# Order of the first two products in the first down period of each group, and of the ScalarE work in the late down periods

A Trainium2 kernel in raw Bass, reviewed for correctness before it was run.

## The reference

~~~python
import math
import jax, jax.numpy as jnp
from jax import lax
import numpy as np
D_MODEL = 1024
BATCH = 1
SEQ = 512
DEPTH = 1
DEC_BATCH = 1
DEC_SEQ = 64
PAST_LEN = 512
CHUNK = 64
HEAD_DIM = 64
A_HEADS = 8
A_KV_HEADS = 2
A_GROUP = A_HEADS // A_KV_HEADS
WINDOW = 128
WIN_CHUNKS = WINDOW // CHUNK
B_HEADS = 4
D_FF = 2816
ROPE_THETA = 10000.0
RMS_EPS = 1e-6
Q_BLOCK = 128
A_Q_COLS = A_HEADS * HEAD_DIM
A_KV_COLS = A_KV_HEADS * HEAD_DIM
B_QK_COLS = 2 * B_HEADS * HEAD_DIM
B_V_COLS = B_HEADS * 2 * HEAD_DIM
IN_COLS = A_Q_COLS + 2 * A_KV_COLS + 2 * B_QK_COLS + B_V_COLS
MIX_WIDTH = A_Q_COLS + B_V_COLS
SCALE = HEAD_DIM ** -0.5
NEG = -1e30
kernel_name = "hybrid_swa_sink_diff_attn_macaron_step"
def rmsnorm(x, g):
    xf = x.astype(jnp.float32)
    y = xf * lax.rsqrt(jnp.mean(xf * xf, axis=-1, keepdims=True) + RMS_EPS)
    return (y * g.astype(jnp.float32)).astype(x.dtype)
def swiglu(x, wg, wu, wd):
    return (jax.nn.silu(x @ wg) * (x @ wu)) @ wd
def rope(x, pos):
    half = HEAD_DIM // 2
    inv = ROPE_THETA ** (-jnp.arange(half, dtype=jnp.float32) / half)
    ang = pos.astype(jnp.float32)[:, None] * inv[None, :]
    cos, sin = jnp.cos(ang)[:, None, :], jnp.sin(ang)[:, None, :]
    xf = x.astype(jnp.float32)
    x1, x2 = xf[..., :half], xf[..., half:]
    return jnp.concatenate([x1 * cos - x2 * sin, x2 * cos + x1 * sin], axis=-1).astype(x.dtype)
def sink_softmax(s, sink):
    m = jnp.maximum(jnp.max(s, axis=-1, keepdims=True), sink)
    p = jnp.exp(s - m)
    return p / (jnp.sum(p, axis=-1, keepdims=True) + jnp.exp(sink - m))
def swa_prompt(q, k, v, sinks):
    b, s = q.shape[:2]
    nc = s // CHUNK
    qc = q.reshape(b, nc, CHUNK, A_KV_HEADS, A_GROUP, HEAD_DIM)
    def band(t):
        tc = t.reshape(b, nc, CHUNK, A_KV_HEADS, HEAD_DIM)
        tp = jnp.pad(tc, ((0, 0), (WIN_CHUNKS, 0), (0, 0), (0, 0), (0, 0)))
        return jnp.concatenate([tp[:, j:j + nc] for j in range(WIN_CHUNKS + 1)], axis=2)
    kb, vb = band(k), band(v)
    key_chunk = jnp.arange(nc)[:, None] - WIN_CHUNKS + jnp.arange(WIN_CHUNKS + 1)[None, :]
    valid = jnp.repeat(key_chunk >= 0, CHUNK, axis=1)
    sc = jnp.einsum('bcqkgd,bcskd->bckgqs', qc, kb, preferred_element_type=jnp.float32) * SCALE
    sc = jnp.where(valid[None, :, None, None, None, :], sc, NEG)
    p = sink_softmax(sc, sinks.astype(jnp.float32).reshape(1, 1, A_KV_HEADS, A_GROUP, 1, 1))
    o = jnp.einsum('bckgqs,bcskd->bcqkgd', p.astype(v.dtype), vb)
    return o.reshape(b, s, A_Q_COLS)
def swa_sample(q, k_all, v_all, sinks):
    b, t = q.shape[:2]
    sc = jnp.einsum('btkgd,bskd->bkgts', q, k_all, preferred_element_type=jnp.float32) * SCALE
    p = sink_softmax(sc, sinks.astype(jnp.float32).reshape(1, A_KV_HEADS, A_GROUP, 1, 1))
    o = jnp.einsum('bkgts,bskd->btkgd', p.astype(v_all.dtype), v_all)
    return o.reshape(b, t, A_Q_COLS)
def diff_weights(sc, lam):
    p = jax.nn.softmax(sc, axis=-1)
    p = p.reshape(p.shape[0], B_HEADS, 2, p.shape[2], p.shape[3])
    return p[:, :, 0] - lam * p[:, :, 1]
def diff_prompt(q, k, v, lam):
    b, s = q.shape[:2]
    nq = s // Q_BLOCK
    qb = q.reshape(b, nq, Q_BLOCK, 2 * B_HEADS, HEAD_DIM).transpose(1, 0, 2, 3, 4)
    key_chunk = jnp.arange(s) // CHUNK
    def one_block(args):
        qblk, i = args
        q_chunk = (i * Q_BLOCK + jnp.arange(Q_BLOCK)) // CHUNK
        sc = jnp.einsum('bqnd,bsnd->bnqs', qblk, k, preferred_element_type=jnp.float32) * SCALE
        sc = jnp.where(key_chunk[None, :] <= q_chunk[:, None], sc, NEG)
        a = diff_weights(sc, lam)
        return jnp.einsum('bhqs,bshe->bqhe', a.astype(v.dtype), v)
    o = lax.map(one_block, (qb, jnp.arange(nq)))
    return o.transpose(1, 0, 2, 3, 4).reshape(b, s, B_HEADS, 2 * HEAD_DIM)
def diff_sample(q, k_all, v_all, lam):
    sc = jnp.einsum('btnd,bsnd->bnts', q, k_all, preferred_element_type=jnp.float32) * SCALE
    a = diff_weights(sc, lam)
    return jnp.einsum('bhts,bshe->bthe', a.astype(v_all.dtype), v_all)
def layer(x, pos, cache, lp, lam_init):
    (g_ffn1, w1g, w1u, w1d, g_mix, w_in, sinks, lq1, lk1, lq2, lk2,
     g_subln, w_out, g_ffn2, w2g, w2u, w2d) = lp
    b, s = x.shape[:2]
    h = x + 0.5 * swiglu(rmsnorm(x, g_ffn1), w1g, w1u, w1d)
    u = rmsnorm(h, g_mix)
    proj = u @ w_in
    cuts = [int(c) for c in np.cumsum([A_Q_COLS, A_KV_COLS, A_KV_COLS, B_QK_COLS, B_QK_COLS])]
    qa, ka, va, qb, kb, vb = jnp.split(proj, cuts, axis=-1)
    qa = rope(qa.reshape(b, s, A_HEADS, HEAD_DIM), pos).reshape(b, s, A_KV_HEADS, A_GROUP, HEAD_DIM)
    ka = rope(ka.reshape(b, s, A_KV_HEADS, HEAD_DIM), pos)
    va = va.reshape(b, s, A_KV_HEADS, HEAD_DIM)
    qb = rope(qb.reshape(b, s, 2 * B_HEADS, HEAD_DIM), pos)
    kb = rope(kb.reshape(b, s, 2 * B_HEADS, HEAD_DIM), pos)
    vb = vb.reshape(b, s, B_HEADS, 2 * HEAD_DIM)
    lq1f, lk1f = lq1.astype(jnp.float32), lk1.astype(jnp.float32)
    lq2f, lk2f = lq2.astype(jnp.float32), lk2.astype(jnp.float32)
    lam = jnp.exp(jnp.sum(lq1f * lk1f)) - jnp.exp(jnp.sum(lq2f * lk2f)) + lam_init
    if cache is None:
        oa = swa_prompt(qa, ka, va, sinks)
        ob = diff_prompt(qb, kb, vb, lam)
        keep = min(WINDOW, s)
        new = (ka[:, s - keep:], va[:, s - keep:], kb, vb)
    else:
        ca_k, ca_v, cb_k, cb_v = cache
        keep = ca_k.shape[1]
        ka_all = jnp.concatenate([ca_k, ka], axis=1)
        va_all = jnp.concatenate([ca_v, va], axis=1)
        oa = swa_sample(qa, ka_all, va_all, sinks)
        ob = diff_sample(qb, jnp.concatenate([cb_k, kb], axis=1), jnp.concatenate([cb_v, vb], axis=1), lam)
        new = (ka_all[:, -keep:], va_all[:, -keep:], kb, vb)
    ob = (rmsnorm(ob, g_subln) * (1.0 - lam_init)).reshape(b, s, B_V_COLS)
    h = h + jnp.concatenate([oa, ob], axis=-1) @ w_out
    h = h + 0.5 * swiglu(rmsnorm(h, g_ffn2), w2g, w2u, w2d)
    return h, new
def setup_inputs(seed: int = 0) -> dict:
    key = jax.random.key(seed)
    ks = jax.random.split(key, 24)
    nrm = jax.random.normal
    a_cache = min(WINDOW, PAST_LEN)
    return {
        "x_prompt": nrm(ks[0], (BATCH, SEQ, D_MODEL), jnp.float32),
        "x_sample": nrm(ks[1], (DEC_BATCH, DEC_SEQ, D_MODEL), jnp.float32),
        "cache_a_k": nrm(ks[2], (DEPTH, DEC_BATCH, a_cache, A_KV_HEADS, HEAD_DIM), jnp.float32),
        "cache_a_v": nrm(ks[3], (DEPTH, DEC_BATCH, a_cache, A_KV_HEADS, HEAD_DIM), jnp.float32),
        "cache_b_k": nrm(ks[4], (DEPTH, DEC_BATCH, PAST_LEN, 2 * B_HEADS, HEAD_DIM), jnp.float32),
        "cache_b_v": nrm(ks[5], (DEPTH, DEC_BATCH, PAST_LEN, B_HEADS, 2 * HEAD_DIM), jnp.float32),
        "ffn1_norm": 1.0 + 0.02 * nrm(ks[6], (DEPTH, D_MODEL), jnp.float32),
        "ffn1_w_gate": nrm(ks[7], (DEPTH, D_MODEL, D_FF), jnp.float32) * D_MODEL ** -0.5,
        "ffn1_w_up": nrm(ks[8], (DEPTH, D_MODEL, D_FF), jnp.float32) * D_MODEL ** -0.5,
        "ffn1_w_down": nrm(ks[9], (DEPTH, D_FF, D_MODEL), jnp.float32) * D_FF ** -0.5,
        "mix_norm": 1.0 + 0.02 * nrm(ks[10], (DEPTH, D_MODEL), jnp.float32),
        "w_in": nrm(ks[11], (DEPTH, D_MODEL, IN_COLS), jnp.float32) * D_MODEL ** -0.5,
        "attn_sinks": 0.5 * nrm(ks[12], (DEPTH, A_HEADS), jnp.float32),
        "lambda_q1": 0.1 * nrm(ks[13], (DEPTH, HEAD_DIM), jnp.float32),
        "lambda_k1": 0.1 * nrm(ks[14], (DEPTH, HEAD_DIM), jnp.float32),
        "lambda_q2": 0.1 * nrm(ks[15], (DEPTH, HEAD_DIM), jnp.float32),
        "lambda_k2": 0.1 * nrm(ks[16], (DEPTH, HEAD_DIM), jnp.float32),
        "subln_norm": 1.0 + 0.02 * nrm(ks[17], (DEPTH, 2 * HEAD_DIM), jnp.float32),
        "w_out": nrm(ks[18], (DEPTH, MIX_WIDTH, D_MODEL), jnp.float32) * MIX_WIDTH ** -0.5,
        "ffn2_norm": 1.0 + 0.02 * nrm(ks[19], (DEPTH, D_MODEL), jnp.float32),
        "ffn2_w_gate": nrm(ks[20], (DEPTH, D_MODEL, D_FF), jnp.float32) * D_MODEL ** -0.5,
        "ffn2_w_up": nrm(ks[21], (DEPTH, D_MODEL, D_FF), jnp.float32) * D_MODEL ** -0.5,
        "ffn2_w_down": nrm(ks[22], (DEPTH, D_FF, D_MODEL), jnp.float32) * D_FF ** -0.5,
        "final_norm": 1.0 + 0.02 * nrm(ks[23], (D_MODEL,), jnp.float32),
    }
def reference(x_prompt, x_sample, cache_a_k, cache_a_v, cache_b_k, cache_b_v,
              ffn1_norm, ffn1_w_gate, ffn1_w_up, ffn1_w_down, mix_norm, w_in, attn_sinks,
              lambda_q1, lambda_k1, lambda_q2, lambda_k2, subln_norm, w_out,
              ffn2_norm, ffn2_w_gate, ffn2_w_up, ffn2_w_down, final_norm):
    past = cache_b_k.shape[2]
    pos_p = jnp.arange(x_prompt.shape[1])
    pos_s = past + jnp.arange(x_sample.shape[1])
    hp, hs = x_prompt, x_sample
    new_p, new_s = [], []
    for l in range(DEPTH):
        lp = (ffn1_norm[l], ffn1_w_gate[l], ffn1_w_up[l], ffn1_w_down[l], mix_norm[l], w_in[l],
              attn_sinks[l], lambda_q1[l], lambda_k1[l], lambda_q2[l], lambda_k2[l], subln_norm[l],
              w_out[l], ffn2_norm[l], ffn2_w_gate[l], ffn2_w_up[l], ffn2_w_down[l])
        lam_init = 0.8 - 0.6 * math.exp(-0.3 * l)
        hp, sp = layer(hp, pos_p, None, lp, lam_init)
        hs, ss = layer(hs, pos_s, (cache_a_k[l], cache_a_v[l], cache_b_k[l], cache_b_v[l]), lp, lam_init)
        new_p.append(sp)
        new_s.append(ss)
    y_prompt = rmsnorm(hp, final_norm)
    y_sample = rmsnorm(hs, final_norm)
    new_a_k_prompt = jnp.stack([t[0] for t in new_p])
    new_a_v_prompt = jnp.stack([t[1] for t in new_p])
    new_b_k_prompt = jnp.stack([t[2] for t in new_p])
    new_b_v_prompt = jnp.stack([t[3] for t in new_p])
    new_a_k_sample = jnp.stack([t[0] for t in new_s])
    new_a_v_sample = jnp.stack([t[1] for t in new_s])
    new_b_k_sample = jnp.stack([t[2] for t in new_s])
    new_b_v_sample = jnp.stack([t[3] for t in new_s])
    return (y_prompt, y_sample, new_a_k_prompt, new_a_v_prompt, new_b_k_prompt, new_b_v_prompt,
            new_a_k_sample, new_a_v_sample, new_b_k_sample, new_b_v_sample)
_drawn_inputs = setup_inputs
def setup_inputs(seed=0):
    import zlib
    import numpy as np
    out = dict(_drawn_inputs(seed))
    spreads = {}
    factors = {'ffn1_norm': 5.35,
     'mix_norm': 2.901,
     'attn_sinks': 64.0,
     'lambda_k1': 3.125,
     'lambda_k2': 2.813,
     'subln_norm': 40.203,
     'ffn2_norm': 23.699,
     'final_norm': 24.406,
     'cache_b_k': 8.0,
     'cache_b_v': 8.0}
    for name, (base, spread) in spreads.items():
        noise = np.random.default_rng([zlib.crc32(name.encode()), seed]).standard_normal(out[name].shape)
        drawn = base * np.exp(spread * noise) if base else spread * noise
        out[name] = __import__('jax').numpy.asarray(drawn.astype(out[name].dtype))
    for name, factor in factors.items():
        out[name] = (out[name] * factor).astype(out[name].dtype)
    return out
~~~

## The kernel before

This version passed the check below.

Parts that the change does not touch are left out, as marked.

~~~python
import concourse.bass as bass
import numpy as np
from concourse import mybir
from contextlib import ExitStack
FP32 = mybir.dt.float32
FP32R = mybir.dt.float32r
ALU = mybir.AluOpType
ACT = mybir.ActivationFunctionType
AX = mybir.AxisListType
P = 128
D_MODEL, D_FF = 1024, 2816
SEQ, DEC = 512, 64
TOK = SEQ + DEC
HALF = TOK // 2
HALF_TILES = -(-HALF // 128)
CHUNK, HEAD = 64, 64
PAST, A_PAST = 512, 128
KD = D_MODEL // P
KF = D_FF // P
PLAIN = 5
PAIRED = 8
TAIL_FROM = 2 * PAIRED
TAIL = KF - TAIL_FROM
KH = KD // 2
PAIRS = 4
B_HEADS = 4
SEQ_TILES = SEQ // P
TOK_TILES = SEQ_TILES + 1
V_COLS = 640
V_HALF = V_COLS // 2
V_K = KD // 2
RAW_SLOTS, BIG_SLOTS = 3, 2
RAW_SMALL, RAW_BIG = 1280, 1536
RAW_WIDTH = 4608
PART = KH * P
PARTS = 7
H_TILES = PAIRED // 2 * PARTS // 2
X_AT = H_TILES - KD
EPS = 1e-6
NEG = -1e30
SCALE = HEAD ** -0.5
LAM_INIT = 0.2
BANK = 512
TILES = ["ka", "qa0", "qa1", "qa2", "qa3"] + [f"{n}b{h}" for h in range(B_HEADS) for n in "kq"]
LEAD = 2
FILL_START = (0, 6)
FILL = ((3, 0), (0, 0), (2, 0), (3, 0), (1, 4), (1, 0), (1, 0), (1, 0), (3, 0), (0, 3), (1, 0), (0, 0), (1, 0), (0, 3), (3, 0), (1, 1), (0, 3), (2, 1), (2, 0), (3, 3), (0, 2), (0, 2), (4, 2), (0, 5), (3, 0), (1, 2), (3, 2), (4, 2), (2, 0), (3, 1), (0, 0), (2, 2), (3, 0), (0, 1), (3, 0), (1, 1), (2, 1), (1, 3), (4, 0), (3, 9))
ACT_SPLITS = (5, 0, 4, 0, 0, 0, 2, 1, 3, 0, 3, 0, 7, 2, 0, 7)
DVE_SPLITS = (8, 17, 8, 6, 8, 0, 4, 2, 4, 10, 8, 0, 9, 9, 9, 21)
ACT_ROOTS = (1, 0, 0, 0)
DVE_ROOTS = (1, 1, 1, 0)
ROOT_ROUNDS = (1, 1, 1, 6)
HEAD_ROUNDS = (2, 4, 3, 7)
EARLY_FIRST = 2
SCORES_FIRST = (2, 5, 8, 12, 15, 16, 17, 18, 19, 21, 24, 29, 31)
V_BLOCKS = 4
ACT_LATE = (2, 5, 6, 11, 14, 16, 18, 26, 29, 32, 33)
PERIODS = [("st", f) for f in range(PLAIN, PAIRED + 1)] + [("sd", 0, e) for e in range(KH)]
PERIODS += [("st", f) for f in range(PAIRED + 1, TAIL_FROM + 1)] + [("sd", 1, e) for e in range(KH)]
PERIODS += [("st", f) for f in range(TAIL_FROM + 1, KF)] + [("sd", 2, e) for e in range(KH - 1)]
N_PERIODS = len(PERIODS)
PERIOD_AT = {k: p for p, k in enumerate(PERIODS)}
BRIDGE = PERIOD_AT[("sd", 2, 0)]
SDS = sum(k[0] == "sd" for k in PERIODS)
ORDER = [KD - 2] + list(range(KD - 2)) + [KD - 1]
FINISHED = {BRIDGE: (0,), BRIDGE + 1: (1, 2), BRIDGE + 2: (3, 4)}
DOWN_SPLIT = 4
LATE = 2048
def k_tiles(p):
    return TAIL // 2 if p >= BRIDGE else KH
def period_key(ffn, p):
    return (PERIODS[p][0], ffn, *PERIODS[p][1:])
FIRST_TILES = 2
FIRST_BLOCKS = [("qk", b) for b in range(FIRST_TILES)] + [("v", c) for c in range(V_BLOCKS)]
# ... lines 75 to 120 left out
LOAD, GROUP, UNIT, LANDING, ROOM = make_counts()
# ... lines 122 to 125 left out
H_EVENTS = [("B", 1), ("A", 1), ("A", 3), ("B", 3)]
H_EVENTS += [(e, f) for f in range(PLAIN, KF - 1, 2) for e in "BA"]
H_EVENTS += [("E", KF - 2), ("B", KF - 1), ("A", KF - 1)]
def h_count(ffn, e, f):
    return len(H_EVENTS) * ffn + H_EVENTS.index((e, f)) + 1
B11, B21, B22, Q5, Q7, Q6, Q4 = 4, 5, 6, 0, 1, 2, 3
def pair_slot(f, slot):
    if f < TAIL_FROM:
        return PARTS * (f % PAIRED // 2) + slot
    return (PARTS + 1) * ((f - TAIL_FROM) // 2) + slot + (slot >= B21)
SPLIT_X, SPLIT_Y, SPLIT_Z = 0, 2176, 1024
SPLIT_LAST = 2560
GENERIC = FIRST_BLOCKS + [("qk", b) for b in range(FIRST_TILES, len(TILES))]
GENERIC += [(half, p) for half in ("oa", "ob") for p in range(KH)] + [("gu", 1, 0, 0), ("gu", 1, 0, 1), ("gu", 1, 1, 0)]
THREE_FROM = len(FIRST_BLOCKS)
# ... lines 141 to 164 left out
FILLERS = [(b, k) for b in range(len(TILES) + KH) for k in range(KD)]
LAST_FILLER = len(TILES) + KH
OA_FROM, OB_FROM = len(TILES) * KD, len(FILLERS)
# ... lines 168 to 172 left out
WARM_UP = 30
SPREAD_AT = 2
Y_GP = 2
# ... lines 176 to 238 left out
UNITS, ROUNDS, EVENTS = make_schedule()
# ... lines 240 to 279 left out
ACT_EVENTS = with_late_scores(with_roots(with_splits(ACT_SPLITS), ACT_ROOTS), ACT_LATE)
DVE_EVENTS = with_roots(with_splits(DVE_SPLITS), DVE_ROOTS)
# ... lines 282 to 284 left out
def hybrid_step(nc, a, o):
    stack = ExitStack()
    with stack:
        def sb(name, shape, dt=FP32, where=stack):
            return where.enter_context(nc.sbuf_tensor(name, shape, dt))
        def sem(name):
            return stack.enter_context(nc.semaphore(name))
# ... lines 292 to 356 left out
        acc = stack.enter_context(nc.psum_tensor("acc", [P, 8, BANK], FP32))
        NORM_BANK, FINAL_BANK, SPREAD_BANK, COPY_BANK = 6, 0, 2, 4
# ... lines 359 to 444 left out
        T_BANK, O_BANK = 6, 7
        OUT_BANK = (2, 0, 4, 6, 0, 2, 4, 6)
        V_BANK = [2, 3, 0, 4, 5]
        V_SUM_BANK, TOK_SUM_BANK = 4, 2
        A_BANK, B_BANK, C_BANK = (0, 4), (1, 5), (2, 6)
        PRODUCTS = ((A_BANK, 0, B11), (C_BANK, 3, Q5), (A_BANK, 4, Q6), (B_BANK, 1, B21), (A_BANK, 5, Q7),
# ... lines 451 to 480 left out
        def down_src(part):
            return down_raw[part].rearrange("p (s n) -> p s n", n=P)
        def side_of(p):
            return (p + 1) % 2
        def st_count(ffn, f):
# ... lines 486 to 488 left out
        DOWN_BANK = (3, 7)
        def wait_up_free(engine, ffn, f):
            if f % 2:
                engine.wait_ge(h_ready, h_count(ffn, "B", f))
            else:
                engine.wait_ge(h_full, KF * ffn + f + 1)
# ... lines 495 to 533 left out
        def _(sp):
# ... lines 535 to 540 left out
            def load_parts(ffn, p):
                slot = LANDING[period_key(ffn, p)][0] - RAW_SLOTS
                n = width(p)
                sp.dma_start(loaded_sums[slot][:, 0:2 * n], period_weights(ffn, p)[:, 3 * n:5 * n]).then_inc(parts_in[slot], 16)
            def load_down(ffn, d):
                sp.wait_ge(split_ready, ROOM[("dn", ffn, d)])
# ... lines 547 to 549 left out
            def load_ffn(ffn):
# ... lines 551 to 558 left out
                for p in range(N_PERIODS):
# ... lines 560 to 564 left out
                    if p == 1:
                        sp.wait_ge(c_ready, KH * (ffn + 1))
                    if p:
                        load_parts(ffn, p)
# ... lines 569 to 632 left out
            for h in range(B_HEADS):
                sp.wait_ge(k_stored[h], 16)
        @block.tensor
        def _(pe):
            def block_ready(key):
                pe.wait_ge(split_ready, GROUP[key] + 1)
            def feature_products(bank, base, k_in_block, hi, lo, k, first, last, token_halves=(0, 1)):
                col = base + k_in_block * P
                for n, (w_part, x_part) in enumerate(((w_hi, hi), (w_hi, lo), (w_lo, hi))):
                    for t in token_halves:
                        m = nc.tensor.matmul(acc[:, bank + t, 0:HALF], w_part[:, col:col + P],
                                             x_part[:, k, t * HALF:(t + 1) * HALF],
                                             start=first and n == 0, stop=last and n == 2)
                return m
            def token_sums(norm, bank):
                pe.wait_ge(ssq_added, KD * (norm + 1))
                for tt in range(TOK_TILES):
                    n_tok = P if tt < SEQ_TILES else DEC
                    m = nc.tensor.matmul(acc[0:n_tok, bank, tt:tt + 1], ssq[:, tt * P:tt * P + n_tok], ones[:, 0:1],
                                         start=True, stop=True)
                m.then_inc(sum_done, 1)
            def spread_roots(norm, bank):
                pe.wait_ge(diag_ready, norm + 1)
                for t in range(2):
                    m = nc.tensor.matmul(acc[:, bank + t, 0:HALF], ones[:], sq[:, t * HALF:(t + 1) * HALF],
                                         start=True, stop=True)
                m.then_inc(spread, 1)
            def gate_up_block(ffn, f, part, steps=range(KD)):
                key = ("gu", ffn, f, part)
                bank = 4 * (f % 2) + 2 * part
                if steps[0] == 0:
                    block_ready(key)
                    if f >= 2:
                        pe.wait_ge((g_out, u_out)[part], KF * ffn + f - 1)
                    elif ffn and f == 0:
                        pe.wait_ge(res_ready, DOWNS + KD - 3 + part)
                    elif f == 1 and part == 1:
                        pe.wait_ge(r_ready, NORMS_BEFORE[ffn] + 1)
                for k in steps:
                    if f == 0 and part == 0:
                        pe.wait_ge(u_ready, norms_u(2 * ffn) + k + 1)
                    if f == 0 and (part, k) == (1, KD - 2 + (ffn == 0)):
                        token_sums(2 * ffn, NORM_BANK)
                    if f == 1 and part == 0 and k == SPREAD_AT:
                        spread_roots(2 * ffn, NORM_BANK)
                    m = feature_products(bank, split_base(key), k, h_hi, h_lo, X_AT + k, k == 0, k == KD - 1)
                    if f == PLAIN - 1 and part == 1 and k == 0:
                        m.then_inc(x0_free, 1)
                if steps[-1] == KD - 1:
                    m.then_inc(block_used, 1)
            def wait_period_banks(ffn, p, n):
                if n not in (P1, P5, P2):
                    return
                if p < 2:
                    pe.wait_ge(u_out, KF * ffn + PLAIN + p - 1)
                    return
                former = PERIODS[p - 2]
                if former[0] == "st":
                    if n == P1:
                        pe.wait_ge(c21_out, st_count(ffn, former[1]) + 1)
                    else:
                        pe.wait_ge(g_out, KF * ffn + former[1] + 1)
                else:
                    pe.wait_ge(d_second if n == P1 else d_first, sd_count(ffn, *former[1:]) + 1)
            def period_products(ffn, p):
                key = period_key(ffn, p)
                group, snaps = GROUP[key], 4 * (N_PERIODS * ffn + p)
                for n, (banks, c, slot) in enumerate(PRODUCTS):
                    pe.wait_ge(split_ready, group + {P1: 1, P5: 2, P6: 3, P2: 1, P7: 2, P3: 3, P4: 4}[n])
                    wait_period_banks(ffn, p, n)
                    if n in (P6, P7, P3, P4):
                        pe.wait_ge(snapped, snaps + {P6: 1, P3: 2, P7: 3, P4: 4}[n])
                    for k in range(k_tiles(p)):
                        if p == 0:
                            pe.wait_ge(c_ready, KH * ffn + k + 1)
                        elif key[0] == "sd" and key[3] == 0:
                            f = PAIRED * key[2] + 2 * k + 1
                            if f == KF - 1:
                                if n in (P1, P5):
                                    pe.wait_ge(h_ready, h_count(ffn, *(("E", f - 1) if n == P1 else ("A", f))))
                            elif n == P1:
                                pe.wait_ge(h_ready, max(h_count(ffn, "A", f), h_count(ffn, "B", f)))
                        if key[0] == "st":
                            x_hi, x_lo = c_hi[:, k, c, :], c_lo[:, k, c, :]
                        else:
                            at = pair_slot(PAIRED * key[2] + 2 * k, slot)
                            x_hi, x_lo = pair_hi[:, at, :], pair_lo[:, at, :]
                        col = n * PART + k * P
                        for e, (w_part, x_part) in enumerate(((w_hi, x_hi), (w_hi, x_lo), (w_lo, x_hi))):
                            m = nc.tensor.matmul(acc[:, banks[side_of(p)], 0:HALF], w_part[:, col:col + P],
                                                 x_part, start=n in (P1, P5, P2) and k == 0 and e == 0,
                                                 stop=k == k_tiles(p) - 1 and e == 2, skip_group_check=True)
                    m.then_inc(block_used, 1)
            def down_products(ffn, d, k, token_halves=(0, 1)):
                f = TAIL_FROM + k
                col = down_k(d, k)
                hi, lo = down_halves(d)
                for n, (w_part, x_part) in enumerate(((hi, pair_hi), (hi, pair_lo), (lo, pair_hi))):
                    for t in token_halves:
                        at = pair_slot(f, B21) + t if f % 2 else pair_slot(f, B11) + t
                        m = nc.tensor.matmul(acc[:, DOWN_BANK[t], 0:HALF], w_part[:, col:col + P], x_part[:, at, :],
                                             start=k == 0 and n == 0, stop=k == TAIL - 1 and n == 2)
                return m
            def wait_down(ffn, d, k):
                key = ("dn", ffn, d)
                if k in (0, DOWN_SPLIT):
                    pe.wait_ge(split_ready, GROUP[key] + 1 + (k > 0))
                if d == KD - 2:
                    pe.wait_ge(h_ready, h_count(ffn, *(("A", KF - 5), ("A", KF - 5), ("A", KF - 3), ("A", KF - 3),
                                                       ("E", KF - 2), ("B", KF - 1))[k]))
                elif k == 0:
                    pe.wait_ge(res_ready, DOWNS_BEFORE[ffn] + 1)
            def down_block(ffn, d):
                for k in range(TAIL):
                    wait_down(ffn, d, k)
                    m = down_products(ffn, d, k)
                m.then_inc(block_used, 1)
            def ffn(ffn_no):
                for f in range(PLAIN):
                    for steps in (range(KD - 2), range(KD - 2, KD)) if ffn_no and f == 0 else (range(KD),):
                        gate_up_block(ffn_no, f, 0, steps)
                        gate_up_block(ffn_no, f, 1, steps)
                for p in range(N_PERIODS):
                    if p == BRIDGE:
                        down_block(ffn_no, KD - 2)
                    period_products(ffn_no, p)
            def last_down_block():
                for t in range(2):
                    for k in range(TAIL):
                        if t == 0:
                            wait_down(1, KD - 1, k)
                        elif k == TAIL - 2:
                            final_sums(0)
                        m = down_products(1, KD - 1, k, (t,))
                    m.then_inc(last_half, 1)
                final_spread(0)
                final_sums(1)
                final_spread(1)
            def wait_sds(ffn_no):
                pe.wait_ge(d_first, SDS * (ffn_no + 1))
                pe.wait_ge(d_second, SDS * (ffn_no + 1))
            def final_sums(t):
# ... lines 775 to 778 left out
                for tt in range(HALF_TILES):
                    n_tok = min(P, HALF - tt * P)
                    tok = slice(t * HALF + tt * P, t * HALF + tt * P + n_tok)
                    nc.tensor.matmul(acc[0:n_tok, FINAL_BANK + t, tt:tt + 1], ssq[:, tok], ones[:, 0:1],
                                     start=True, stop=False)
                    m = nc.tensor.matmul(acc[0:n_tok, FINAL_BANK + t, tt:tt + 1], sq[:, tok], ones[:, 0:1],
                                         start=False, stop=True)
                m.then_inc(sum_done, 1)
            def final_spread(t):
                pe.wait_ge(diag_ready, 4 + t)
                for bank in (COPY_BANK, SPREAD_BANK):
                    m = nc.tensor.matmul(acc[:, bank + t, 0:HALF], ones[:], sq[:, t * HALF:(t + 1) * HALF],
                                         start=True, stop=True)
                    m.then_inc(spread, 1)
            pe.wait_ge(set_up, 1)
            for _ in range(WARM_UP):
                nc.tensor.matmul(acc[:, NORM_BANK, 0:P], ones[:], ones[:], start=True, stop=True)
            ffn(0)
            down_block(0, KD - 1)
# ... lines 798 to 845 left out
            def scores(n):
                kind, t, i = UNITS[n]
                bank = pair(n)
                names = ("ka", f"qa{t}") if kind[0] == "A" else (f"kb{t}", f"qb{t}")
                pe.wait_ge(rope_done, max(TILES.index(x) for x in names) + 1)
                wait_scores_banks(pe, n)
                if n == 0:
# ... lines 853 to 946 left out
            def oa_step(p, k):
# ... lines 948 to 954 left out
                if p == 0 and k < KH:
                    pe.wait_ge(mix_ready, max(c for n, c in mix_count.items() if mix_tile(n) == k))
                kk = k % KH
                m = feature_products(0, split_base(("oa", p)) + (k - kk) * P, kk, mix_hi, mix_lo, kk, kk == 0, kk == KH - 1)
# ... lines 959 to 962 left out
            def ob_step(d, k):
                bank = OUT_BANK[d]
                if k == 0:
                    if d % 2 == 0:
                        block_ready(("ob", d // 2))
                    if d >= 4:
                        pe.wait_ge(res_ready, DOWNS + max(d - 3, 2))
                    elif d == 1:
                        pe.wait_ge(oa_added, KD)
# ... lines 972 to 980 left out
                if d == 0:
                    pe.wait_ge(mix_ready, max(c for n, c in mix_count.items() if mix_tile(n) == PAIRS + k))
                col = split_base(("ob", d // 2)) + ((d % 2) * KH - KH) * P
                m = feature_products(bank, col, KH + k, mix_hi, mix_lo, KH + k, k == 0, k == KH - 1)
# ... lines 985 to 1009 left out
        def _(act):
# ... lines 1011 to 1022 left out
            def hi_loaded_sums(ffn, p):
                slot, count = LANDING[period_key(ffn, p)]
                act.wait_ge(raw_sum[slot - RAW_SLOTS], count)
                act.wait_ge(block_used, former_used(ffn, p, P7))
                nc.scalar.activation(parts_of(w_hi, P5, P7 - P5, p), loaded_of(ffn, p), ACT.Copy).then_inc(hi_ready, 1)
            def hi_sums(ffn, p):
                act.wait_ge(sum_ready, 2 * (N_PERIODS * ffn + p) + 2)
                act.wait_ge(block_used, former_used(ffn, p, P3))
                nc.scalar.activation(parts_of(w_hi, P6, P3 - P6, p), w_sum[:, :, 0:width(p)], ACT.Copy).then_inc(hi_ready, 1)
            def hi_a1(ffn, p):
                hi_cols(parts_of(w_hi, P1, P2 - P1, p), raw_of(ffn, p)[:, 1:3, :], period_key(ffn, p),
# ... lines 1034 to 1037 left out
            def hi_down(ffn, d, part):
                act.wait_ge(down_in, 32 * (2 * ffn + d - (KD - 2) + 1))
                act.wait_ge(block_used, UNIT[("st", ffn, KF - 1)] + ((DOWN_SPLIT, TAIL)[part] if d == KD - 2 else PARTS))
                nc.scalar.activation(down_cols(down_halves(d)[0], d, part), down_src(part), ACT.Copy).then_inc(hi_ready, 1)
            def square(d):
# ... lines 1043 to 1073 left out
            def pair_hi_b(ffn_no, f):
# ... lines 1075 to 1077 left out
                elif f in (PAIRED + 1, 2 * PAIRED + 1):
                    act.wait_ge(block_used, UNIT[("sd", ffn_no, f // PAIRED - 1, KH - 1)] + PARTS)
                at = pair_slot(f, B21)
                nc.scalar.activation(pair_hi[:, at:at + 2, :], side[:, 6:8, :], ACT.Copy).then_inc(hhi_ready, 1)
            def pair_hi_a(ffn_no, f):
                act.wait_ge(q_ready, KF // 2 * ffn_no + f // 2 + 1)
                at, n = pair_slot(f, Q5), a_parts(f)
                nc.scalar.activation(pair_hi[:, at:at + n, :], side[:, 0:n, :], ACT.Copy).then_inc(hhi_ready, 1)
            def pair_hi_e(ffn_no, f):
                act.wait_ge(h_full, KF * ffn_no + f + 1)
                at = pair_slot(f, B11)
                nc.scalar.activation(pair_hi[:, at:at + 2, :], side[:, 4:6, :], ACT.Copy).then_inc(hhi_ready, 1)
            def comb_hi(ffn_no, j):
                act.wait_ge(comb_ready, KH * ffn_no + j + 1)
                b = comb[:, j % 2]
                nc.scalar.activation(c_hi[:, j, 0, :], b[:, 0, :], ACT.Copy)
                nc.scalar.activation(c_hi[:, j, 1:PARTS, :], b[:, 2:PARTS + 1, :], ACT.Copy).then_inc(chi_ready, 1)
            def plain_gate_up(ffn_no, f):
                if f == 0:
# ... lines 1097 to 1118 left out
                else:
# ... lines 1120 to 1122 left out
                    pair_hi_b(ffn_no, f - 1)
            def snap(to, ffn_no, p, n):
                key = period_key(ffn_no, p)
                wait_snap_free(ffn_no, p, n)
                act.wait_ge(block_used, UNIT[key] + n + 1)
                scale = (1.0 if key[0] == "st" else 0.5) * (-1.0 if n in (P5, P7) else 1.0)
                nc.scalar.activation(to, acc[:, PRODUCTS[n][0][side_of(p)], 0:HALF], ACT.Copy,
                                     scale=scale).then_inc(snapped, 1)
            def take_c21(ffn_no, p):
                f = PERIODS[p][1]
                act.wait_ge(block_used, UNIT[period_key(ffn_no, p)] + PARTS)
                wait_up_free(act, ffn_no, f - 1)
                nc.scalar.activation(up[:, 0:HALF], acc[:, A_BANK[side_of(p)], 0:HALF], ACT.Copy,
                                     scale=-1.0).then_inc(c21_out, 1)
            def wait_snap_free(ffn_no, p, n):
                if n in (P1, P6):
                    if p == 0:
                        act.wait_ge(c_ready, KH * (ffn_no + 1))
                    elif p > 1:
                        former = PERIODS[p - 2]
                        if former[0] == "st":
                            act.wait_ge(g_out, KF * ffn_no + former[1] + 1)
                        else:
                            act.wait_ge(d_part, 3 * sd_count(ffn_no, *former[1:]) + 2)
                elif p:
                    former = PERIODS[p - 1]
                    if former[0] == "st":
                        act.wait_ge(u_out, KF * ffn_no + former[1] + 1)
                    else:
                        act.wait_ge(d_part, 3 * sd_count(ffn_no, *former[1:]) + (1 if n == P5 else 3))
            def period(ffn_no, p):
                former = PERIODS[p - 1] if p else ("st", PLAIN - 1)
                f = former[1] if former[0] == "st" else None
                if p == 0:
                    hi_sums(ffn_no, p)
                elif f is not None:
                    take_c21(ffn_no, p - 1)
                hi_a22(ffn_no, p)
                if p and f is not None:
                    silu(ffn_no, f)
                snap(snap_g[:, p % 2, 0, :], ffn_no, p, P1)
                snap(snap_u[:, 1, :], ffn_no, p, P5)
                snap(snap_g[:, p % 2, 1, :], ffn_no, p, P6)
                if p == BRIDGE - 1:
                    pair_hi_e(ffn_no, KF - 2)
                    hi_down(ffn_no, KD - 2, 0)
                    snap(snap_u[:, 0, :], ffn_no, p, P7)
                    hi_down(ffn_no, KD - 2, 1)
                    hi_a1(ffn_no, p + 1)
                    silu(ffn_no, KF - 1)
                    take_c21(ffn_no, p)
                    pair_hi_b(ffn_no, KF - 1)
                    hi_loaded_sums(ffn_no, p + 1)
                    pair_hi_a(ffn_no, KF - 1)
                    hi_sums(ffn_no, p + 1)
                    return
                if f is not None and f % 2:
                    pair_hi_b(ffn_no, f)
                hi_a1(ffn_no, p + 1)
                snap(snap_u[:, 0, :], ffn_no, p, P7)
                hi_loaded_sums(ffn_no, p + 1)
                if f is not None and f % 2:
                    pair_hi_a(ffn_no, f)
                hi_sums(ffn_no, p + 1)
            def late_period(ffn_no, p):
                last = p == N_PERIODS - 1
                done = FINISHED[p]
                hi_a22(ffn_no, p)
                if p == BRIDGE:
                    hi_down(ffn_no, KD - 1, 0)
                    hi_down(ffn_no, KD - 1, 1)
                elif ffn_no == 0:
                    next_hi(ffn_no, done[0])
                snap(snap_g[:, p % 2, 0, :], ffn_no, p, P1)
                if p > BRIDGE:
                    next_square(ffn_no, done[0])
                snap(snap_u[:, 1, :], ffn_no, p, P5)
                if ffn_no == 0:
                    next_hi(ffn_no, done[-1])
                snap(snap_g[:, p % 2, 1, :], ffn_no, p, P6)
                next_square(ffn_no, done[-1])
                if not last:
                    hi_a1(ffn_no, p + 1)
                elif ffn_no == 0:
                    hi_block(("qk", 0))
                snap(snap_u[:, 0, :], ffn_no, p, P7)
                if not last:
                    hi_loaded_sums(ffn_no, p + 1)
                    hi_sums(ffn_no, p + 1)
            def residual_next(norm, d, count):
                act.wait_ge(res_ready, count + d + 1)
                act.wait_ge(ssq_added, KD * norm + d)
                u_hi_part(norm, d)
                nc.scalar.activation(sq[:], res[:, d, :], ACT.Square).then_inc(sq_ready, 1)
            def wait_finished(ffn_no, i):
                d = ORDER[i]
                if d >= KD - 2:
                    act.wait_ge(res_ready, DOWNS_BEFORE[ffn_no] + d - (KD - 2) + 1)
                    return
                n = sd_count(ffn_no, 2, d // 2)
                if d % 2 == 0:
                    act.wait_ge(d_first, n + 1)
                else:
                    act.wait_ge(d_part, 3 * n + 3)
                    act.wait_ge(d_second, n + 1)
            def next_hi(ffn_no, i):
                wait_finished(ffn_no, i)
                u_hi_part(1, ORDER[i])
            def next_square(ffn_no, i):
                norm = 2 * ffn_no + 1
                wait_finished(ffn_no, i)
                if i < 2:
                    act.wait_ge(h_ready, h_count(ffn_no, "A", KF - 1))
                else:
                    act.wait_ge(ssq_added, KD * norm + i - 1)
                nc.scalar.activation((sq, h_even)[i % 2], res[:, ORDER[i], :], ACT.Square).then_inc(sq_ready, 1)
            def ffn(ffn_no):
                for f in range(PLAIN):
                    plain_gate_up(ffn_no, f)
                for p in range(BRIDGE):
                    period(ffn_no, p)
                for p in range(BRIDGE, N_PERIODS):
                    late_period(ffn_no, p)
                for i in (KD - 3, KD - 2):
                    if ffn_no == 0:
                        next_hi(ffn_no, i)
                    next_square(ffn_no, i)
                if ffn_no == 0:
                    hi_block(("qk", 1))
                    next_hi(ffn_no, KD - 1)
                    next_square(ffn_no, KD - 1)
            ffn(0)
# ... lines 1255 to 1279 left out
            def exps(n):
# ... lines 1281 to 1288 left out
                if kind == "A":
                    nc.scalar.activation(st[:, par, 3, :], st[:, par, 2, :], ACT.Exp)
                    for s in range(4):
                        m = nc.scalar.activation(pr[:, 256 * s:256 * (s + 1)],
# ... lines 1293 to 1403 left out
        def _(dve):
# ... lines 1405 to 1431 left out
            def weight_sums(ffn, p):
                key = period_key(ffn, p)
                made = 2 * (N_PERIODS * ffn + p)
                slot, count = LANDING[key]
                dve.wait_ge(raw_sum[slot - RAW_SLOTS], count)
                dve.wait_ge(raw_in[slot], count)
                if p == 0:
                    dve.wait_ge(c_ready, KH * (ffn + 1))
                else:
                    dve.wait_ge(split_ready, GROUP[period_key(ffn, p - 1)] + 3)
# ... lines 1442 to 1481 left out
            def hidden(ffn_no, f):
# ... lines 1483 to 1487 left out
                if f % 2 == 0 and f:
                    dve.wait_ge(h_ready, h_count(ffn_no, "A", f - 1))
                elif ffn_no and f == 0:
                    dve.wait_ge(h_ready, len(H_EVENTS))
                nc.vector.tensor_tensor(to, up, gate[:], ALU.mult).then_inc(h_full, 1)
                if f % 2 == 0:
# ... lines 1494 to 1501 left out
            def pair_lo_b(ffn_no, f):
                dve.wait_ge(hhi_ready, h_count(ffn_no, "B", f))
                at = pair_slot(f, B21)
                nc.vector.tensor_tensor(pair_lo[:, at:at + 2, :], side[:, 6:8, :], pair_hi[:, at:at + 2, :].bitcast(FP32),
                                        ALU.subtract).then_inc(h_ready, 1)
            def pair_lo_a(ffn_no, f):
                dve.wait_ge(q_ready, KF // 2 * ffn_no + f // 2 + 1)
                dve.wait_ge(hhi_ready, h_count(ffn_no, "A", f))
                at, n = pair_slot(f, Q5), a_parts(f)
                nc.vector.tensor_tensor(pair_lo[:, at:at + n, :], side[:, 0:n, :], pair_hi[:, at:at + n, :].bitcast(FP32),
                                        ALU.subtract).then_inc(h_ready, 1)
            def pair_lo_e(ffn_no, f):
                dve.wait_ge(h_full, KF * ffn_no + f + 1)
                dve.wait_ge(hhi_ready, h_count(ffn_no, "E", f))
                at = pair_slot(f, B11)
                nc.vector.tensor_tensor(pair_lo[:, at:at + 2, :], side[:, 4:6, :], pair_hi[:, at:at + 2, :].bitcast(FP32),
                                        ALU.subtract).then_inc(h_ready, 1)
            def combine(ffn_no, j):
                b = comb[:, j % 2]
                if j > 1 or ffn_no:
                    dve.wait_ge(c_ready, KH * ffn_no + max(j - 1, 0))
                for e in range(2):
                    m = nc.vector.scalar_tensor_tensor(out=b[:, 2 * e:2 * e + 2, :].rearrange("p c n -> p (c n)"),
# ... lines 1525 to 1534 left out
            def combine_lo(ffn_no, j):
# ... lines 1536 to 1539 left out
                nc.vector.tensor_tensor(c_lo[:, j, 1:PARTS, :], b[:, 2:PARTS + 1, :],
                                        c_hi[:, j, 1:PARTS, :].bitcast(FP32), ALU.subtract).then_inc(c_ready, 1)
            def roots(norm):
                dve.wait_ge(rms_done, norm + 1)
# ... lines 1544 to 1595 left out
            def add_first(ffn_no, p, step):
# ... lines 1597 to 1600 left out
                if step == 0:
# ... lines 1602 to 1604 left out
                    nc.vector.tensor_tensor(two, two, snap_u[:, 1, :], ALU.add).then_inc(d_part, 1)
                    nc.vector.tensor_tensor(halves(one), halves(one), snap_g[:, p % 2], ALU.add).then_inc(d_part, 1)
                elif step == 1:
                    dve.wait_ge(snapped, snaps + 4)
# ... lines 1609 to 1616 left out
            def add_second(ffn_no, p):
                _, c, e = PERIODS[p]
                dve.wait_ge(block_used, UNIT[period_key(ffn_no, p)] + PARTS)
                two = res[:, 2 * e + 1, 0:HALF]
                nc.vector.scalar_tensor_tensor(out=two, in0=acc[:, A_BANK[side_of(p)], 0:HALF], scalar=-0.5, in1=two,
# ... lines 1622 to 1949 left out
        def _(gp):
            steps = [0]
            def then(ins):
                steps[0] += 1
                ins.then_inc(gp_step, 1)
                gp.wait_ge(gp_step, steps[0])
            def rotated(dst):
                for part in range(8):
# ... lines 1958 to 1963 left out
            def sums(norm):
                gp.wait_ge(sum_done, SUMS_BEFORE[norm])
                if norm != 2:
                    gp.wait_ge(h_ready, h_count(norm // 2, "A", KF - 1))
                clear_sums(norm)
                for d in range(KD - 1 if norm == 3 else KD):
# ... lines 1970 to 1973 left out
            def add_weights(ffn):
                for p in range(N_PERIODS):
                    key = period_key(ffn, p)
                    slot, count = LANDING[key]
                    gp.wait_ge(parts_in[slot - RAW_SLOTS], count)
                    n = 2 * width(p)
                    nc.gpsimd.dma_start(loaded_sums[slot - RAW_SLOTS][:, 0:n], period_weights(ffn, p)[:, 0:n],
                                        accum_op=ALU.add).then_inc(raw_sum[slot - RAW_SLOTS], 16)
            add_weights(0)
            sums(1)
# ... lines 1984 to 1991 left out
            for b, name in enumerate(TILES):
                gp.wait_ge(turn_done, b + 1)
                for part in range(6):
                    cols = slice(part * TOK // 6, (part + 1) * TOK // 6)
                    steps[0] += 1
                    nc.gpsimd.tensor_tensor(turned[:, cols], turned[:, cols], trig[:, 1, cols],
                                            ALU.mult).then_inc(gp_step, 1)
                gp.wait_ge(gp_step, steps[0])
                gp.wait_ge(x_out, b + 1)
                if name == "ka":
# ... lines 2002 to 2004 left out
                else:
# ... lines 2006 to 2008 left out
                    if former:
                        gp.wait_ge(scores_done, max(score_at[n] for n in former) + 1)
                    if name[0] == "k":
                        if int(name[2]) >= 2:
# ... lines 2013 to 2016 left out
                    else:
# ... lines 2018 to 2021 left out
                        if before:
                            gp.wait_ge(scores_done, max(score_at[n] for n in before) + 1)
                        for e in range(2):
                            rows = slice(HEAD * e, HEAD * e + HEAD)
# ... lines 2026 to 2041 left out
KV_STORES = 16 * 7
ONE_LATER = tuple(f for f in range(PLAIN, KF - 1, 2) if f not in (PAIRED - 1, TAIL_FROM - 1))
def a_parts(f):
    return 4 if f == KF - 1 else 6 if f > TAIL_FROM else 5
NORMS_BEFORE = (0, 2)
SUMS_BEFORE = (0, 1, 2, 3)
DOWNS = 2
DOWNS_BEFORE = (0, DOWNS + KD)
last_round = {u: r for r, (u, _) in enumerate(ROUNDS)}
units_bs = [n for n, u in enumerate(UNITS) if u[0] == "Bs"]
HEAD_ORDER = np.concatenate([np.arange(0, 16), np.arange(32, 48), np.arange(16, 32), np.arange(48, 64)])
def kernel(**inputs):
# ... lines 2054 to 2100 left out
    dims = np.tile(HEAD_ORDER, 2)
# ... lines 2102 to 2105 left out
    sink_s = np.concatenate([np.tile(sinks[0:4], (HEAD, 1)), np.tile(sinks[4:8], (HEAD, 1))], axis=0)
    lam = np.concatenate([x[n][0] for n in ("lambda_q1", "lambda_k1", "lambda_q2", "lambda_k2")])[None]
    small = np.concatenate([np.tile(sink_p, (P, 1)), sink_s, x["subln_norm"][0][:, None], np.tile(lam, (P, 1))], axis=1)
# ... lines 2109 to 2129 left out
    a = {k: nc.dram_tensor(f"in_{k}", v.shape, mybir.dt.from_np(v.dtype), kind="ExternalInput").ap()
         for k, v in arrays.items()}
    o = {k: nc.dram_tensor(f"out_{k}", s, FP32, kind="ExternalOutput").ap() for k, s in outs.items()}
# ... lines 2133 to 2148 left out
~~~

## The change

In the first down period of a group, the last k step of the first product waits for the newest hidden tiles. The change splits `period_products` into `product_steps`, so that TensorE runs the early k steps of both P1 and P5 before it takes the last step of either. In the late periods ScalarE takes its PSUM snapshots first and makes the high parts of the next norm's input afterwards. TensorE then waits less for `snapped`.

~~~diff
--- before.py
+++ after.py
@@ -693,37 +693,50 @@
                     else:
                         pe.wait_ge(g_out, KF * ffn + former[1] + 1)
                 else:
                     pe.wait_ge(d_second if n == P1 else d_first, sd_count(ffn, *former[1:]) + 1)
-            def period_products(ffn, p):
+            def product_steps(ffn, p, n, steps):
                 key = period_key(ffn, p)
                 group, snaps = GROUP[key], 4 * (N_PERIODS * ffn + p)
-                for n, (banks, c, slot) in enumerate(PRODUCTS):
+                banks, c, slot = PRODUCTS[n]
+                if steps[0] == 0:
                     pe.wait_ge(split_ready, group + {P1: 1, P5: 2, P6: 3, P2: 1, P7: 2, P3: 3, P4: 4}[n])
                     wait_period_banks(ffn, p, n)
                     if n in (P6, P7, P3, P4):
                         pe.wait_ge(snapped, snaps + {P6: 1, P3: 2, P7: 3, P4: 4}[n])
-                    for k in range(k_tiles(p)):
-                        if p == 0:
-                            pe.wait_ge(c_ready, KH * ffn + k + 1)
-                        elif key[0] == "sd" and key[3] == 0:
-                            f = PAIRED * key[2] + 2 * k + 1
-                            if f == KF - 1:
-                                if n in (P1, P5):
-                                    pe.wait_ge(h_ready, h_count(ffn, *(("E", f - 1) if n == P1 else ("A", f))))
-                            elif n == P1:
-                                pe.wait_ge(h_ready, max(h_count(ffn, "A", f), h_count(ffn, "B", f)))
-                        if key[0] == "st":
-                            x_hi, x_lo = c_hi[:, k, c, :], c_lo[:, k, c, :]
-                        else:
-                            at = pair_slot(PAIRED * key[2] + 2 * k, slot)
-                            x_hi, x_lo = pair_hi[:, at, :], pair_lo[:, at, :]
-                        col = n * PART + k * P
-                        for e, (w_part, x_part) in enumerate(((w_hi, x_hi), (w_hi, x_lo), (w_lo, x_hi))):
-                            m = nc.tensor.matmul(acc[:, banks[side_of(p)], 0:HALF], w_part[:, col:col + P],
-                                                 x_part, start=n in (P1, P5, P2) and k == 0 and e == 0,
-                                                 stop=k == k_tiles(p) - 1 and e == 2, skip_group_check=True)
+                for k in steps:
+                    if p == 0:
+                        pe.wait_ge(c_ready, KH * ffn + k + 1)
+                    elif key[0] == "sd" and key[3] == 0 and n in (P1, P5):
+                        f = PAIRED * key[2] + 2 * k + 1
+                        if f == KF - 1:
+                            pe.wait_ge(h_ready, h_count(ffn, *(("E", f - 1) if n == P1 else ("A", f))))
+                        elif n == P1:
+                            pe.wait_ge(h_ready, max(h_count(ffn, "A", f), h_count(ffn, "B", f)))
+                    if key[0] == "st":
+                        x_hi, x_lo = c_hi[:, k, c, :], c_lo[:, k, c, :]
+                    else:
+                        at = pair_slot(PAIRED * key[2] + 2 * k, slot)
+                        x_hi, x_lo = pair_hi[:, at, :], pair_lo[:, at, :]
+                    col = n * PART + k * P
+                    for e, (w_part, x_part) in enumerate(((w_hi, x_hi), (w_hi, x_lo), (w_lo, x_hi))):
+                        m = nc.tensor.matmul(acc[:, banks[side_of(p)], 0:HALF], w_part[:, col:col + P],
+                                             x_part, start=n in (P1, P5, P2) and k == 0 and e == 0,
+                                             stop=k == k_tiles(p) - 1 and e == 2, skip_group_check=True)
+                if steps[-1] == k_tiles(p) - 1:
                     m.then_inc(block_used, 1)
+            def period_products(ffn, p):
+                kind, *at = PERIODS[p]
+                n_k = k_tiles(p)
+                if kind == "sd" and at[1] == 0:
+                    for steps in (range(n_k - 1), range(n_k - 1, n_k)):
+                        for n in (P1, P5):
+                            product_steps(ffn, p, n, steps)
+                    rest = range(P6, PARTS)
+                else:
+                    rest = range(PARTS)
+                for n in rest:
+                    product_steps(ffn, p, n, range(n_k))
             def down_products(ffn, d, k, token_halves=(0, 1)):
                 f = TAIL_FROM + k
                 col = down_k(d, k)
                 hi, lo = down_halves(d)
@@ -1190,17 +1203,17 @@
                 hi_a22(ffn_no, p)
                 if p == BRIDGE:
                     hi_down(ffn_no, KD - 1, 0)
                     hi_down(ffn_no, KD - 1, 1)
-                elif ffn_no == 0:
-                    next_hi(ffn_no, done[0])
                 snap(snap_g[:, p % 2, 0, :], ffn_no, p, P1)
                 if p > BRIDGE:
+                    if ffn_no == 0:
+                        next_hi(ffn_no, done[0])
                     next_square(ffn_no, done[0])
                 snap(snap_u[:, 1, :], ffn_no, p, P5)
+                snap(snap_g[:, p % 2, 1, :], ffn_no, p, P6)
                 if ffn_no == 0:
                     next_hi(ffn_no, done[-1])
-                snap(snap_g[:, p % 2, 1, :], ffn_no, p, P6)
                 next_square(ffn_no, done[-1])
                 if not last:
                     hi_a1(ffn_no, p + 1)
                 elif ffn_no == 0:
~~~

## The check

The check is the build for the chip, then a run in the instruction-level simulator with its race detector on. The run must end, and the outputs must be finite and agree with the reference within bounds. The ways it can end:

A. it passes
B. a data race: two accesses to the same memory (SBUF, PSUM or DRAM) that nothing orders, a PSUM bank conflict among them
C. a semaphore race: a wait that different increments can meet, or an increment or clear that is not ordered with a wait and can change what the wait sees
D. deadlock or hang: instructions wait on each other for ever, whether the build finds the cycle, the simulator stops, or the run times out
E. NaN or inf turns up in an output or on the way
F. wrong values: finite, but they differ from the reference by more than the check allows
G. a read of memory that was never written or still holds another tile's data, or an access out of bounds
H. the build refuses the kernel: no space, an operand or instruction that the hardware rules do not allow, or a check of the builder such as low-precision accumulation
I. the chip stops the program with an error

## The review, before the run

**Product order and counts.** `PRODUCTS` is indexed by n, and snaps wait on `UNIT[key] + n + 1`. P1, P5 and P6 are therefore 0, 1 and 2, and `range(P6, PARTS)` covers the other five. In a split period, `block_used` rises when `steps[-1] == k_tiles(p) - 1`. P1's last step precedes P5's, so the period still gives seven increments in the old order. With four k tiles the pieces are `range(3)` and `range(3, 4)`; at `BRIDGE` they are `range(2)` and `range(2, 3)`.

**Hidden tiles.** The split periods are 4, 16 and 25.
- In periods 4 and 16, P1 at step k waits for the larger of the A and B counts of f = 8c+2k+1. P5's step k always follows P1's step k, so its Q5 slot is ready.
- In period 25, k = 0 and 1 are covered the same way. For k = 2, P1 waits for `("E", 20)` and P5 for `("A", 21)`.
- Adding `n in (P1, P5)` to the outer test drops no wait, because other n never waited there.

**PSUM.** Two accumulation groups are now open at once, in A_BANK (0, 4) and C_BANK (2, 6). They are different banks, so `start` on P5 cannot clear P1's written bits; the Trainium skill's PSUM page gives the cleared region as one bank. `wait_period_banks` still runs at `steps[0] == 0`. Two periods back is always a "st" period (7, 15 or 20). P5 waits for its `g_out`, and no cover is borrowed from P1's late `h_ready` wait.

**Deadlock from P5's earlier waits.** P5 now asks for `group + 2` before P1 has finished. ScalarE issues `hi_loaded_sums(p)` during period p-1, before `snap` of P1(p), and that call waits on `raw_sum` and on the former period's P7. VectorE's visible use of these snaps, `add_first` step 0, needs P5's snap as well, so it already had to follow P5's weights. No path from P1(p) completing to P5's weights is visible.

**Weights overwritten.** `hi_loaded_sums(p + 1)` waits for P7 of period p, and `hi_sums(p + 1)` for P3. Both follow the split products, so no column still in use is replaced.

**ScalarE order.** In FFN 1 the sequence is unchanged. In FFN 0, `next_hi` moves only past snaps. Its order against `next_square`, the weight `hi_*` calls and other `next_hi` calls stays, and so does the order of `snapped`. Each snap has its own `wait_snap_free` and `block_used` waits, and each `next_hi` its own `wait_finished`. The u write becomes later, which is the safe direction for readers of the old contents.

**Least trusted place.** VectorE's late-period order is not shown. A hang needs VectorE to wait for a u high part before it supplies something the earlier snap needs.
- `next_hi(1)` now follows P1(26), which needs the first weight group of 26. ScalarE makes `hi_a1(26)` before `snap` of P7(25), and tile 0 cannot finish until that snap. The low part most naturally precedes tile 0's low part.
- `next_hi(2)` now follows P6(26), which needs the third group of 26. `hi_sums(26)` is issued at the end of `late_period(25)`. VectorE would have to place that group's low part after tile 1's low part, while the old code already put tile 1's high part after snap P5(26). That order would have stalled TensorE badly.
- In period 27, P1 and P5 need `d_second` and `d_first` of 25. Tile 2 needs `d_first` of 26, which naturally comes later.
- At `BRIDGE`, `next_hi(0)` now follows P6(25). It hangs only if VectorE delays the sums of 25 behind that tile.

**Numerics and build.** Each bank receives the same products in the same order. Shapes, operands and start flags are unchanged, and the new Python names are local.

Chances: A 88%, B 3%, C 1%, D 6%, E 0.3%, F 1%, G 0.4%, H 0.2%, I 0.1%.

Forecast: A

## The result

The version passed the check.

## An earlier try

An earlier version of this change failed with a data race:

~~~text
RaceCondition: Single-core race (core 0)
READ(h_hi) without proper synchronization with prior op WRITE(h_hi) which is Activation instruction #91, but this READ is only synchronized with Activation instructions through #90.
Prior Instruction I-9210 : ACT Activation wait:S[q_ready]>=4 out=[dt.float32r@h_hi_set+6048:[[8064, 128], [1, 1440]]] in=[dt.float32@side_set:[[2304, 128], [1, 1440]], 0, 1, 0] func=ActivationFunctionType.Copy  update:S[hhi_ready]++1
Current Instruction I-1372 :  PE Matmult wait:S[h_ready]>=7 out=[dt.float32@acc_set+2048:[[4096, 128], [1, 288]]] in=[dt.float32r@h_hi_set+7200:[[8064, 128], [1, 288]], dt.float32r@w_hi_set+384:[[3584, 128], [1, 128]]] start_tensor_calc=False stop_tensor_calc=False tile_size=(128, 128) tile_position=(0, 0) 
~~~

From that version to this one:

~~~diff
--- before.py
+++ after.py
@@ -704,20 +704,20 @@
                     if n in (P6, P7, P3, P4):
                         pe.wait_ge(snapped, snaps + {P6: 1, P3: 2, P7: 3, P4: 4}[n])
                 for k in steps:
                     if p == 0:
                         pe.wait_ge(c_ready, KH * ffn + k + 1)
                     elif key[0] == "sd" and key[3] == 0 and n in (P1, P5):
                         f = PAIRED * key[2] + 2 * k + 1
                         if f == KF - 1:
                             pe.wait_ge(h_ready, h_count(ffn, *(("E", f - 1) if n == P1 else ("A", f))))
-                        else:
-                            pe.wait_ge(h_ready, h_count(ffn, "B" if n == P1 else "A", f))
+                        elif n == P1:
+                            pe.wait_ge(h_ready, max(h_count(ffn, "A", f), h_count(ffn, "B", f)))
                     if key[0] == "st":
                         x_hi, x_lo = c_hi[:, k, c, :], c_lo[:, k, c, :]
                     else:
                         at = pair_slot(PAIRED * key[2] + 2 * k, slot)
                         x_hi, x_lo = pair_hi[:, at, :], pair_lo[:, at, :]
                     col = n * PART + k * P
                     for e, (w_part, x_part) in enumerate(((w_hi, x_hi), (w_hi, x_lo), (w_lo, x_hi))):
                         m = nc.tensor.matmul(acc[:, banks[side_of(p)], 0:HALF], w_part[:, col:col + P],
                                              x_part, start=n in (P1, P5, P2) and k == 0 and e == 0,
~~~

## Which parts matter

Each of these was run through the same check:

- the change without its part at lines 1194 to 1202 (from `elif ffn_no == 0:`) of the kernel before: passed the check

## Why

**Hidden tiles: the place an earlier try got wrong.** The high parts behind the A event of f=7 are written by `pair_hi_a`, and `pair_lo_a` raises `h_ready` for it. The write starts at slot `Q5` = 0 and covers `a_parts(f)` = 5 slots, so it includes slot 4, which is `B11`. P1 reads `B11` and P5 reads `Q5`. Both therefore need the A event. By `H_EVENTS` the count for B of f=7 is 7 and for A is 8.

The earlier try gave P1 `"B" if n == P1 else "A"`, and the detector stopped it. The numbers place the failure:
- The write starts at `h_hi_set+6048` = 21·288, which is `pair_slot(7, Q5)`, and spans 1440 = 5·288 elements.
- The read is at `h_hi_set+7200` = 25·288, which is `pair_slot(7, B11)`, with weight column 384 (k=3 of P1).
- The output is at `acc_set+2048`, bank 4, which is `A_BANK[side_of(4)]`. This is period 4, FFN 0.
- The matmul waits `h_ready>=7`, and the write is one ScalarE instruction beyond what it is ordered with. That fits `period`, where `hi_loaded_sums(ffn_no, p + 1)` stands directly before `pair_hi_a(ffn_no, f)`.

The passing version keeps the old wait, `max(h_count(ffn, "A", f), h_count(ffn, "B", f))`, on P1. For f=7 that is 8.

**P5 now runs before P1's last step.** P5's first steps used to inherit every hidden-tile wait from a finished P1. Now P5's steps inherit only P1's waits through the last step of the same piece of the two-piece loop. That is enough, because the same piece of steps runs P1 first and P1's wait at k covers A. In period 25, k=2 is f=21: P1 waits for `("E", 20)`, whose write covers `B11` and the next slot. P5 waits for `("A", 21)`, which also counts past `("B", 21)` for the later products.

**`block_used`.** Each product still increments once, at `steps[-1] == k_tiles(p) - 1`, and P1's last step precedes P5's. Snaps that wait for `UNIT[key] + n + 1` keep their meaning. An increment after each piece would have added two per split period and released `snap` early.

**PSUM.** P1 and P5 hold open groups in `A_BANK` and `C_BANK`, which are different banks. P5's `start` therefore cannot restart P1's sum. Two groups in one bank and quadrant, each opened with `start` as here, could not have been interleaved in this way.

**No deadlock from P5's earlier wait.** P5 asks for `group + 2` before P1 ends. In code order on ScalarE, `hi_loaded_sums` for period 4 precedes `pair_hi_a` of f=7, which P1's last step needs. The snaps of period 4 come later still. On ScalarE the high parts of these weights therefore do not wait for P1; how VectorE orders the low parts is in lines left out. For period 25 the same call follows `pair_hi_e` and also precedes the snaps.

**ScalarE order.** In FFN 1 the sequence is the same as before. In FFN 0 the two `next_hi` calls only move past snaps, and each keeps `wait_finished`. The version without this part passed, so the product split stands by itself. The full version passed, so the move adds no fault that the check finds on top of it. The move without the split was not run.

**Not settled.** The VectorE order in the late periods is in lines left out. The pass, not a line shown, excludes a cycle there. No run gives the time saved.

## On a chip

The pass does not time the kernel, and nothing shown says whether TensorE waits less on a chip. That P1 and P5 may stay open together rests on the skill page on PSUM, which reports from measurements that `first_mm` clears bits only in the output's own bank.

## The review in hindsight

The review was right. The deciding step was "P1 at step k waits for the larger of the A and B counts of f = 8c+2k+1. P5's step k always follows P1's step k, so its Q5 slot is ready." That is the very wait whose weaker form failed in the earlier try.

The step is sound, since the larger count covers both events, but it leaves one thing unsaid. It names the slot P5 reads but never says which event writes P1's own slot, `B11`. It accepted the larger count as sufficient without showing which of the two counts is needed. `pair_hi_a` with `a_parts(f)` = 5 covers slots 0 to 4 and so includes `B11`, which makes A the needed one. A reviewer who had stopped at the letter B in `B11` could have passed the failing form.

The deadlock doubt about VectorE's late-period order was rightly kept small. It was labelled as resting on lines not shown.

## What to carry to other kernels

When a loop over products is reordered so that a later product starts before an earlier one ends, list the waits the later product used to inherit and show which remain in front of each of its steps. When a wait is narrowed to one event, work out from the writer's start slot and slot count which event writes each slot read, and do not go by the names. Check that a split loop still raises its completion semaphore once per product and in the old order, wherever the waiters' counts are left as they were. For accumulation groups left open together, check whether they share a PSUM bank and quadrant: there a second `start` loses the first group's partial sum, and the groups must also write disjoint columns.
